# A change to a kernel

A Trainium2 kernel in raw Bass. Each change is traced through the code before it is run; then its result is given, and at the end why.

## The inputs

From the reference program:

~~~python
D_MODEL = 1024
BATCH = 1
SEQ = 512
DEPTH = 2
GRID_W = 64
CTX_LEN = 256
N_EVEN = (DEPTH + 1) // 2
N_ODD = DEPTH // 2
EPS = 1e-6
ML_HEADS = 4
ML_DK = 64
ML_DV = 128
ML_CHUNK = 64
SC_WIDTH = D_MODEL // 2
CONV_K = 3
HYB_SIZES = (ML_HEADS * ML_DK, ML_HEADS * ML_DK, ML_HEADS * ML_DV, ML_HEADS * ML_DV, 4 * ML_HEADS, SC_WIDTH, SC_WIDTH, SC_WIDTH)
HYB_IN = sum(HYB_SIZES)
HYB_OUT = ML_HEADS * ML_DV + SC_WIDTH
ATT_HEADS = 16
KV_HEADS = 4
HEAD_DIM = 64
ATT_IN = (ATT_HEADS + 2 * KV_HEADS) * HEAD_DIM
Q_BLOCK = 128
ROPE_THETA = 10000.0
MLP_HIDDEN = 4 * D_MODEL
MEM_LEN = 256
ROPE_THETA_2 = 500000.0
MLA_HEADS = 8
MLA_NOPE = 64
MLA_ROPE = 32
MLA_V = 64
MLA_Q_LORA = 384
MLA_KV_LORA = 256
DIFF_HEADS = 8
DIFF_D = 64
DIFF_ROT = DIFF_D // 4
MEM_HEADS = 4
MEM_HD = 128
N_BRANCH = 3
D_FF = 4 * D_MODEL
DEEPNORM_ALPHA = (2 * DEPTH) ** 0.25
DEEPNORM_BETA = (8 * DEPTH) ** -0.25
LN_EPS = 1e-5
MLA_OUT = MLA_HEADS * MLA_V
DIFF_QK = DIFF_HEADS * 2 * DIFF_D
def setup_inputs(seed=0):
    out = dict(first_inputs(seed))
    for name, value in second_inputs(seed + 1).items():
        if name != "x":
            out[name + "_2"] = value
    return out
def setup_inputs(seed=0):
    import zlib
    import numpy as np
    out = dict(_drawn_inputs(seed))
    spreads = {}
    factors = {'mlstm_norm_g': 5.931,
     'q_norm_g': 8.0,
     'k_norm_g': 8.0,
     'b_gate_2': 8.0,
     'mla_q_norm_2': 8.0,
     'mla_kv_norm_2': 8.0,
     'mla_w_uq_2': 3.527,
     'diff_lambda_2': 5.394,
     'diff_subln_2': 8.0}
    for name, (base, spread) in spreads.items():
        noise = np.random.default_rng([zlib.crc32(name.encode()), seed]).standard_normal(out[name].shape)
        drawn = base * np.exp(spread * noise) if base else spread * noise
        out[name] = __import__('jax').numpy.asarray(drawn.astype(out[name].dtype))
    for name, factor in factors.items():
        out[name] = (out[name] * factor).astype(out[name].dtype)
    return out
~~~

## The kernel

This version passes the check below. Parts that the changes do not touch are left out, as marked.

~~~python
from contextlib import ExitStack, contextmanager
import concourse.bass as bass
from concourse import mybir
F32, F32R, I32 = mybir.dt.float32, mybir.dt.float32r, mybir.dt.int32
ACT, ALU, AXX = mybir.ActivationFunctionType, mybir.AluOpType, mybir.AxisListType.X
P = 128
D, KT = 1024, 8
CTX, SEQ = 256, 512
TOK = CTX + SEQ
HALF = TOK // 2
X0 = CTX
EPS, LN_EPS = 1e-6, 1e-5
# ... lines 13 to 18 left out
WORDS = 1024
# ... lines 20 to 22 left out
class Count:
    def __init__(self, credit=0):
        self.base, self.k = credit, 0
    def next(self, n=1):
        self.k += n
        return self.base + self.k
# ... lines 29 to 34 stand in the diff
        self.at, self.count, self.uses = 0, Count(), [Count() for _ in range(4)]
    def take(self, pe):
        b = self.at % 4
        self.at += 1
        pe.wait_ge(self.free[b], self.uses[b].next())
        return b
    def look(self, eng):
        b = self.at % 4
        self.at += 1
        eng.wait_ge(self.done, self.count.next())
        return b
    def skip(self, n=1):
        self.at += n
        self.count.next(n)
@contextmanager
def repeat(eng, trips, tiles, n_tiles, counts=(), chain=None):
    shape = ((1, n_tiles),) if isinstance(n_tiles, int) else n_tiles
    if tiles.free is None:
        pairs = [(tiles.count, sum(t * n for t, n in shape))]
    else:
        pairs = [(tiles.uses[b], sum(t * ((n - b + 3) // 4) for t, n in shape)) for b in range(4)]
    pairs += list(counts)
    if chain:
        pairs.append((chain[1], chain[2]))
    starts = [(c.base, c.k) for c, _ in pairs]
    tiles.at = 0
    eng.sem_inc(tiles.entered, 1)
    with eng.Fori(0, trips) as i:
        for (c, s), (b, k) in zip(pairs, starts):
            c.base, c.k = b + k + i * s, 0
        yield i
        if chain:
            eng.wait_ge(chain[0], chain[1].base + chain[1].k)
            assert chain[1].k < chain[2], chain[1].k
            eng.sem_inc(chain[0], chain[2] - chain[1].k)
            chain[1].k = chain[2]
        for c, s in pairs:
            assert c.k == s, (c.k, s, [x is c for x, _ in pairs].index(True), len(pairs))
    tiles.at = 0
    for (c, s), (b, k) in zip(pairs, starts):
        c.base, c.k = b, k + trips * s
def build(nc, a, out, n_blocks, extra):
    with ExitStack() as ctx:
        def sb(name, shape, dt=F32):
            return ctx.enter_context(nc.sbuf_tensor(name, shape, dt))
        def sem(name):
            return ctx.enter_context(nc.semaphore(name))
        psum = ctx.enter_context(nc.psum_tensor("psum", [P, 8, 512], F32))
        X = sb("X", [P, KT, TOK])
        Hh, Hl = sb("Hh", [P, KT, TOK], F32R), sb("Hl", [P, KT, TOK], F32R)
        Gh, Gl = sb("Gh", [P, KT, TOK], F32R), sb("Gl", [P, KT, TOK], F32R)
        raw = sb("raw", [P, 2, WORDS])
        Wh, Wl = sb("Wh", [P, 2, WORDS], F32R), sb("Wl", [P, 2, WORDS], F32R)
        M = sb("M", [P, 4096])
        hand = sb("hand", [P, 2, 512])
        Ph, Pl = sb("Ph", [P, 2, 512], F32R), sb("Pl", [P, 2, 512], F32R)
        Qh, Ql = sb("Qh", [P, 512], F32R), sb("Ql", [P, 512], F32R)
        Kh, Kl = sb("Kh", [P, TOK], F32R), sb("Kl", [P, TOK], F32R)
        Vh, Vl = sb("Vh", [P, 6, P], F32R), sb("Vl", [P, 6, P], F32R)
        diag = sb("diag", [P, 4, P], F32R)
        S0, S1 = sb("S0", [P, 512]), sb("S1", [P, 512])
        tab = sb("tab", [P, 4 * SEQ])
        const = sb("const", [P, CONST_COLS])
        ident, ones, bones, rot0, rot1, rot2 = (const[:, i * P:(i + 1) * P] for i in range(6))
        groups_to_rows = const[:, 6 * P:6 * P + 2]
        onesr = sb("onesr", [P, P], F32R)
        vec = sb("vec", [P, NVEC])
        lvec = sb("lvec", [P, NLVEC])
        mod = sb("mod", [P, 12, KT, 2])
        sc = sb("sc", [P, 64])
        acol = sb("acol", [P, 2, 6, 4])
# ... lines 106 to 111 stand in the diff
        arow = M[:, 3328:4096]
        w_landed = [sem("w_landed0"), sem("w_landed1")]
        w_high, w_low = sem("w_high"), sem("w_low")
        tile_done = sem("tile_done")
        bank_free = [sem(f"bank_free{b}") for b in range(4)]
        acc_done, acc_free = sem("acc_done"), sem("acc_free")
        handed, hand_free = sem("handed"), sem("hand_free")
        v_chain, a_chain = sem("v_chain"), sem("a_chain")
        for_pe, for_act = sem("for_pe"), sem("for_act")
        loaded, layer_loaded, stored = sem("loaded"), sem("layer_loaded"), sem("stored")
        masks_loaded = sem("masks_loaded")
        ada_landed = [sem(f"ada_landed{s}") for s in range(4)]
        stage_landed = [sem(f"stage_landed{s}") for s in range(ADA_SLOTS)]
# ... lines 125 to 130 stand in the diff
        pe_program(nc, block, names, n_blocks)
        @block.sync
        def _(sp):
            sp.dma_start(const[:], a["const"]).then_inc(loaded, 16)
            sp.dma_start(vec[:], a["vec"]).then_inc(loaded, 16)
            for dst, src in ((X[:, :, 0:CTX], a["ctxT"].rearrange("(k p) t -> p k t", p=P)),
                             (X[:, :, X0:TOK], a["xT"].rearrange("(k p) t -> p k t", p=P))):
                sp.dma_start(dst, src).then_inc(loaded, 16)
# ... lines 139 to 143 left out
            for s in range(2):
                sp.dma_start(raw[:, s], a["wstream"][s, :, :]).then_inc(w_landed[s], 16)
            sp.wait_ge(*ada_read[ADA_FIRST - 1])
            sp.dma_start(M[:, 3072:3328], a["masks"]).then_inc(masks_loaded, 16)
            def load_weights(i, s):
                sp.wait_ge(w_low, 2 * i + s + 1)
                sp.dma_start(raw[:, s], a["wstream"][2 * i + s, :, :]).then_inc(w_landed[s], 16)
            staged = ADA_FIRST
            for n in range(2, 28):
                while staged < ADA_BLOCKS and staged - ADA_FIRST - ADA_SLOTS < 4 * (n - 2):
# ... lines 154 to 156 left out
                    sp.dma_start(stage[:, s], a["ada"][staged, :, :]).then_inc(stage_landed[s], 16)
# ... lines 158 to 164 left out
            sp.dma_start(out.rearrange("(k p) t -> p k t", p=P), X[:, :, X0:TOK]).then_inc(stored, 16)
            sp.wait_ge(stored, 16)
        @block.gpsimd
        def _(pool):
            pool.sem_inc(w_low, 2)
            with pool.Fori(0, n_blocks // 2) as i:
                for s in range(2):
# ... lines 172 to 175 left out
                    last.then_inc(w_low, 1)
        act_program(nc, block, names, n_blocks, extra)
        dve_program(nc, block, names, a, out)
VEC, LVEC = {}, {}
for table, items in ((VEC, (("cc", 16), ("ada_b", 96), ("n1g", 16), ("n2g", 16), ("gate_b", 4), ("mg", 4), ("conv_w", 12),
# ... lines 181 to 183 left out
    at = 0
# ... lines 185 to 189 left out
def parts_of(t0, n):
    for p0, pn, c in PARTS:
        lo, hi = max(t0, p0), min(t0 + n, p0 + pn)
        if lo < hi:
            yield lo, hi, c
ML_KEYS = {0: ((0, "f"), (1, "fb"), (0, "b")), 1: tuple((kt, "fb") for kt in range(6))}
def ml_range(group, kt, d):
    n = SEQ if group else CTX
    j = kt - 2 if group else kt
# ... lines 199 to 206 stand in the diff
PI_BELOW = 3.1415925
ROUND = 1.5 * 2 ** 23
def act_program(nc, block, v, n_blocks, extra):
    X, M, hand, raw, Wh, psum, vec, lvec, sc, tab = (v[n] for n in ("X", "M", "hand", "raw", "Wh", "psum", "vec", "lvec", "sc", "tab"))
    S0, S1, D32 = v["S0"], v["S1"], v["D32"]
    handed, hand_free, a_chain, for_act = v["handed"], v["hand_free"], v["a_chain"], v["for_act"]
    @block.scalar
    def _(act):
        tiles = Tiles(v["tile_done"], v["loops_entered"])
        blocks, landed = [0], [Count(), Count()]
        slots, given, wants, own = [0], Count(), Count(), Count()
        p_slot, pv = [0], Count()
        def next_weights():
            s = blocks[0] % 2
            blocks[0] += 1
            act.wait_ge(v["w_landed"][s], landed[s].next(16))
            act.activation(Wh[:, s], raw[:, s], ACT.Copy).then_inc(v["w_high"], 1)
        def give(src, func, n, p=slice(0, P), pieces=None, **kw):
            s = slots[0] % 2
            slots[0] += 1
            act.wait_ge(hand_free, given.next())
            if pieces is None:
                pieces = ((slice(0, n), src, kw),)
            for cols, one, k in pieces:
                last = act.activation(hand[p, s, cols], one, func, **k)
# ... lines 232 to 241 stand in the diff
            next_weights()
            return b
        def used_beside_ada(n, point):
            for _ in range(n):
                b = tiles.look(act)
# ... lines 247 to 254 left out
        def norm(segs, mean=False, squared=False):
            if mean:
                from_bank(tiles.look(act), segs[0][1], ACT.Copy, scale=1.0 / D)
            if not squared:
                act.wait_ge(for_act, wants.next())
# ... lines 260 to 262 left out
        def shifted_rms(segs, layer, which):
            shift = 0 if which == 0 else 3
            for i, (t0, n, k) in enumerate((t0, n, k) for t0, n in segs for k in range(KT)):
                act.wait_ge(for_act, wants.next())
# ... lines 267 to 269 left out
                last.then_inc(handed, 1)
        def shifted_layer_norm(bcol, to_h):
            for k in range(KT):
                act.wait_ge(for_act, wants.next())
# ... lines 274 to 276 left out
                act.activation(X[:, k, X0:TOK], T, ACT.Identity, bias=bias).then_inc(handed, 1)
# ... lines 278 to 287 left out
        def attend(nk, keys_per, scale, ahead=None):
            tiles.skip(4 * keys_per)
            if ahead:
                ahead()
            for kt in range(nk):
                b = tiles.look(act)
                act.wait_ge(v["acc_done"], pv.next())
                ps = p_slot[0] % 2
                p_slot[0] += 1
                act.activation(v["Ph"][:, ps], psum[:, b, :], ACT.Exp, scale=scale)
                act.activation(psum[:, b, :], psum[:, b, :], ACT.Exp, scale=scale).then_inc(handed, 1)
        def sums(*copies):
            act.wait_ge(v["acc_done"], pv.base + (pv.k + 2))
            for dst, src in copies:
                last = act.activation(S0[dst, :], src, ACT.Copy)
            last.then_inc(handed, 1)
# ... lines 304 to 314 left out
        norm(ALL_SEGS, squared=True)
# ... lines 316 to 327 left out
        for h in range(ML_HEADS):
            point = used_beside_ada(2, point)
            point = used_beside_ada(2, point)
            for group, n in ((0, CTX), (1, SEQ)):
# ... lines 332 to 348 left out
                act.wait_ge(for_act, wants.next())
# ... lines 350 to 368 left out
        act.wait_ge(for_act, wants.next())
# ... lines 370 to 389 left out
        act.wait_ge(for_act, wants.next())
        act.dma_start(M[:, 0:512].bitcast(I32), v["a"]["pos"]).then_inc(v["layer_loaded"], 16)
        for j in range(2):
            for t in (2 * j + 1, 2 * j):
                act.wait_ge(for_act, wants.next())
                act.activation(tab[:, t * 512:(t + 1) * 512], S0[:], ACT.Sin).then_inc(v["sines"], 1)
        act.wait_ge(for_act, wants.next())
# ... lines 397 to 409 stand in the diff
            bs = []
            for j in range(2 if paired else 1):
                b = used()
                from_bank(b, SEQ, ACT.Sigmoid, bias=lvec[:, LVEC["b_gate"] + i * KT + m + j:LVEC["b_gate"] + i * KT + m + j + 1])
# ... lines 414 to 417 left out
    for _ in range(6):
# ... lines 419 to 421 left out
        from_bank(tiles.look(act), SEQ, ACT.Sqrt, scale=1.0 / n, bias=sc[:, 60:61])
    with loop(4, 24, 2, 0, 0, 8):
        for _ in range(2):
            used(3)
            tiles.skip(1)
# ... lines 427 to 455 stand in the diff
            used()
            used()
            used()
            attend(2, 1, 128 ** -0.5)
    branch(2, True)
    for m in range(KT):
        used()
    norm(X_SEGS, mean=True)
    shifted_layer_norm(LVEC["ln1_b"], True)
# ... lines 465 to 470 stand in the diff
    psum, S0, S1, M, tab, diag, onesr = (v[n] for n in ("psum", "S0", "S1", "M", "tab", "diag", "onesr"))
    ones, bones, ident, rot0, rot1, rot2 = (v[n] for n in ("ones", "bones", "ident", "rot0", "rot1", "rot2"))
    @block.tensor
    def _(pe):
        tiles = Tiles(v["tile_done"], v["loops_entered"], v["bank_free"])
        n_block, low, ready, acc = [0], Count(2), Count(), Count()
        p_slot = [0]
        def weights(width=P):
            s = n_block[0] % 2
# ... lines 480 to 487 stand in the diff
            pe.matmul(dst, a[0], b[0], start=first, stop=False)
            pe.matmul(dst, a[0], b[1], start=False, stop=False)
            return pe.matmul(dst, a[1], b[0], start=False, stop=last)
        def project(w, cols, act, t0, n, per_k=None, ks=range(KT), m=P):
            b = tiles.take(pe)
            for k in ks:
                if per_k:
                    wait_ready(per_k)
                mm = mm3(psum[0:m, b, 0:n], (w[0][:, k, cols], w[1][:, k, cols]),
                         (act[0][:, k, t0:t0 + n], act[1][:, k, t0:t0 + n]), k == ks[0], k == ks[-1])
            mm.then_inc(v["tile_done"], 1)
        def project_tokens(w, cols, act_tile, token_tiles, ks=range(KT)):
            b = tiles.take(pe)
            n = cols.stop - cols.start
            for i, tt in enumerate(token_tiles):
                for k in ks:
                    mm = mm3(psum[:, b, i * n:(i + 1) * n], (act_tile(0, k, tt), act_tile(1, k, tt)),
                             (w[0][:, k, cols], w[1][:, k, cols]), k == ks[0], k == ks[-1])
            mm.then_inc(v["tile_done"], 1)
        def exact(dst_rows, n, lhsT, rhs):
            b = tiles.take(pe)
            pe.matmul(psum[0:dst_rows, b, 0:n], lhsT, rhs, start=True, stop=True).then_inc(v["tile_done"], 1)
        H, G = (Hh, Hl), (Gh, Gl)
# ... lines 511 to 528 left out
        def attend(rows, nk, keys_per, accs, wait_acc=True, ahead=None):
            width = nk * P // keys_per
            for qb in range(4):
                for c in range(keys_per):
                    b = tiles.take(pe)
                    pe.matmul(psum[:, b, 0:width], Qh[rows, qb * P:(qb + 1) * P], Kh[rows, c * width:(c + 1) * width],
                              start=True, stop=True).then_inc(v["tile_done"], 1)
# ... lines 536 to 538 left out
            def scores(kt):
                b = tiles.take(pe)
                keys = slice(kt * P, (kt + 1) * P)
                mm3(psum[:, b, :], (Kh[rows, keys], Kl[rows, keys]), (Qh[rows, :], Ql[rows, :]), True, False)
                pe.matmul(psum[:, b, :], onesr[:], diag[:].rearrange("p b q -> p (b q)"), start=False,
                          stop=True).then_inc(v["tile_done"], 1)
# ... lines 545 to 588 left out
                    mm.then_inc(v["tile_done"], 1)
# ... lines 590 to 596 left out
            mm.then_inc(v["tile_done"], 1)
# ... lines 598 to 616 left out
            mm.then_inc(v["tile_done"], 1)
# ... lines 618 to 640 left out
                def values(kt, d, count):
                    wait_ready()
                    s = p_slot[0] % 2
                    p_slot[0] += 1
                    j = "fb".index(d)
                    lo, hi, _ = ml_range(group, kt, d)
                    c, first, last = slice(lo, hi), d not in started, count
                    started.add(d)
                    mm3(psum[:, 4 + j, c], (Vh[:, kt, :], Vl[:, kt, :]), (Ph[:, s, c], Pl[:, s, c]), first, last)
                    pe.matmul(psum[:, 6 + j, c], onesr[:], Ph[:, s, c], start=first, stop=False)
                    pe.matmul(psum[:, 6 + j, c], onesr[:], Pl[:, s, c], start=False, stop=last).then_inc(v["acc_done"], 1)
# ... lines 652 to 657 left out
                            True, True).then_inc(v["tile_done"], 1)
# ... lines 659 to 707 left out
        for m in range(KT):
            w = weights()
            project(w, slice(0, P), G, X0, SEQ)
        stats(X_SEGS)
# ... lines 712 to 718 stand in the diff
            for m in range(6):
                w = weights()
                project(w, slice(0, P), H, X0, SEQ)
            wait_ready()
            exact(96, SEQ, rot1[0:96, 0:96], S0[0:96, :])
# ... lines 724 to 729 left out
            with loop(4, 24, 2, 2 * 7, 1):
                for e in range(2):
# ... lines 732 to 736 left out
                    for k in range(3):
                        mm = mm3(psum[0:96, b, :], (uq[0][:, k], uq[1][:, k]), cq[k], k == 0, k == 2)
                    mm.then_inc(v["tile_done"], 1)
                    b = tiles.take(pe)
                    out = psum[:, b, :].rearrange("p (a t) -> p a t", a=2)
                    for k in range(2):
                        mm = mm3(out, (ukv[0][:, k], ukv[1][:, k]), ckv[k], k == 0, k == 1)
                    mm.then_inc(v["tile_done"], 1)
                    project_tokens(ukv, slice(64, 128),
                                   lambda part, k, tt: H[part][:, 2 * k + tt // 2, (tt % 2) * P:(tt % 2 + 1) * P],
                                   range(4), range(2))
                    wait_ready()
                    exact(96, SEQ, rot1[0:96, 0:96], S0[0:96, :])
# ... lines 750 to 781 stand in the diff
                    w = weights()
                    project(w, slice(0, P), H, X0, SEQ)
                    w = weights()
                    project(w, slice(0, P), G, 0, CTX)
# ... lines 786 to 789 left out
            branch(2, (weights, project, wait_ready), H, G, True)
            for m in range(KT):
                w = weights()
                project(w, slice(0, P), G, X0, SEQ, per_k=1 if m == 0 else 0)
            stats(X_SEGS, mean=True)
# ... lines 795 to 800 stand in the diff
        for _ in range(2 if paired else 1):
            project(weights(), slice(0, P), H, X0, SEQ)
        if m == 0:
            wait_ready()
# ... lines 805 to 810 left out
def dve_program(nc, block, v, a, out):
    X, M, tab, hand, psum, S0, S1 = (v[n] for n in ("X", "M", "tab", "hand", "psum", "S0", "S1"))
    Hh, Hl, Gh, Gl, Kh, Kl, Qh, Ql, Vh, Vl, Ph, Pl = (v[n] for n in ("Hh", "Hl", "Gh", "Gl", "Kh", "Kl", "Qh", "Ql", "Vh", "Vl", "Ph", "Pl"))
    vec, lvec, mod, sc, ident, ones, diag, acol = (v[n] for n in ("vec", "lvec", "mod", "sc", "ident", "ones", "diag", "acol"))
    D32, selh, masks, arow = v["D32"], v["selh"], v["masks"], v["arow"]
    chain_sem = v["v_chain"]
    @block.vector
    def _(dve):
        tiles = Tiles(v["tile_done"], v["loops_entered"])
        chain, took, pv = Count(), Count(), Count()
        slot, p_slot = [0], [0]
        A = sc[:, 0:16]
        def do(ins):
            ins.then_inc(chain_sem, 1)
            dve.wait_ge(chain_sem, chain.next())
        def tt(dst, x, y, op):
            do(dve.tensor_tensor(dst, x, y, op))
        def ts(dst, x, s0, op0, s1=None, op1=None):
            do(dve.tensor_scalar(dst, x, s0, s1, op0, op1) if op1 else dve.tensor_scalar(dst, x, s0, None, op0))
        def stt(dst, x, s, y, op0, op1):
            do(dve.scalar_tensor_tensor(out=dst, in0=x, scalar=s, in1=y, op0=op0, op1=op1))
        def cp(dst, x):
            do(dve.tensor_copy(dst, x))
        def split(hi, lo, x):
            cp(hi, x)
            tt(lo, x, hi.bitcast(F32), ALU.subtract)
        def split_to(hi, lo, x):
            ts(hi, x, 1.0, ALU.mult)
            tt(lo, x, hi.bitcast(F32), ALU.subtract)
        def take(n, p=slice(0, P)):
            dve.wait_ge(v["handed"], took.next())
            s = slot[0] % 2
            slot[0] += 1
            return hand[p, s, 0:n]
        def give_back():
            dve.sem_inc(v["hand_free"], 1)
        def look():
            b = tiles.look(dve)
            return b
        def free(b):
            dve.sem_inc(v["bank_free"][b], 1)
        def for_pe():
# ... lines 853 to 860 stand in the diff
        def bank_rstd(dst, n):
            b = look()
            rstd_of(dst, n)
            free(b)
# ... lines 865 to 875 left out
        def rms(segs, layer, which, summed=False):
            shift, scale = (0, 1) if which == 0 else (3, 4)
            T = (tab[:, 0:SEQ], tab[:, SEQ:2 * SEQ])
# ... lines 879 to 886 left out
            for j, (t0, n) in enumerate(segs):
                for k in range(KT + 1):
# ... lines 889 to 893 left out
                    if k > 0:
                        dve.wait_ge(v["handed"], took.next())
# ... lines 896 to 899 left out
        def layer_norm(gcol, bcol, to_h):
# ... lines 901 to 921 left out
            T = lambda k: M[:, k * SEQ:(k + 1) * SEQ]
# ... lines 923 to 967 left out
        def attend(nk, keys_per, ahead=None):
# ... lines 969 to 1000 left out
        def reciprocal_sums():
            dve.wait_ge(v["handed"], took.next())
            do(dve.reciprocal(S0[:], S0[:]))
# ... lines 1004 to 1007 left out
            dve.sem_inc(v["acc_free"], 1)
# ... lines 1009 to 1012 left out
        def values(b, dst, n_tiles, width):
            split(Vh[:, dst:dst + n_tiles, 0:width], Vl[:, dst:dst + n_tiles, 0:width],
                  psum[:, b, 0:n_tiles * width].rearrange("p (a d) -> p a d", d=width))
            free(b)
        dve.wait_ge(v["loaded"], 64)
        dve.sem_inc(v["acc_done"], 2)
        dve.sem_inc(v["acc_free"], 1)
# ... lines 1020 to 1094 left out
        for h in range(ML_HEADS):
# ... lines 1096 to 1112 left out
            for group, g0, n in ((0, 0, CTX), (1, X0, SEQ)):
# ... lines 1114 to 1132 left out
                T = tab[:, 0:n]
# ... lines 1134 to 1146 left out
                dve.sem_inc(v["acc_free"], 1)
# ... lines 1148 to 1203 left out
        with loop(4, 68, 30, 24, links=544) as g:
# ... lines 1205 to 1270 left out
        for_act()
        dve.wait_ge(v["layer_loaded"], 48)
        for k in range(KT):
            half = M[:, k * CTX:(k + 1) * CTX]
# ... lines 1275 to 1281 stand in the diff
                tt(sc[0:64, 16 + j:17 + j], lvec[0:64, lam + 2 * j:lam + 2 * j + 1], lvec[0:64, lam + 2 * j + 1:lam + 2 * j + 2], ALU.mult)
            for_pe()
            b = look()
            neg_lam, gain = sc[:, 18:19], sc[:, 19:20]
# ... lines 1286 to 1314 left out
            T, R = M[:, 5 * SEQ:6 * SEQ], (M[:, 6 * SEQ:7 * SEQ], M[:, 7 * SEQ:8 * SEQ])
# ... lines 1316 to 1347 left out
            def branch(n, paired):
                for_pe()
                step = 2 if paired else 1
                for m in range(0, KT, step):
                    gates = [look() for _ in range(step)]
                    for j in range(step):
                        b = look()
                        dst = M[:, (m + j) * SEQ:(m + j + 1) * SEQ]
                        if n == 0:
                            tt(dst, psum[:, b, :], take(SEQ), ALU.mult)
                        else:
                            tt(S0[:], psum[:, b, :], take(SEQ), ALU.mult)
                            tt(dst, dst, S0[:], ALU.add)
                        give_back()
# ... lines 1362 to 1416 stand in the diff
                    b = look()
                    split(Qh[:], Ql[:], psum[:, b, :])
                    free(b)
                    b = look()
# ... lines 1421 to 1428 left out
                    dve.sem_inc(v["acc_free"], 1)
# ... lines 1430 to 1437 left out
                free(b)
            layer_norm(LVEC["ln1_g"], LVEC["ln1_b"], True)
            ts(X[:, :, X0:TOK], X[:, :, X0:TOK], ALPHA, ALU.mult)
            mlp(X_SEGS, None)
# ... lines 1442 to 1447 stand in the diff
def weight_blocks(w):
    import numpy as np
    def block(m, cols, rows=slice(None), width=P):
        part = m[rows, cols:cols + width]
# ... lines 1452 to 1456 left out
    def mlp(w1, w2):
# ... lines 1458 to 1596 left out
~~~

## The check

Each version is built for the chip and then run in the instruction-level simulator with its race detector on. The run must end, and the outputs must be finite and agree with the reference within bounds. A version can fail by a data race, a semaphore race, a deadlock, NaN or inf, wrong values, a read of memory that it has not written, or a refusal by the build. The simulator fills memory that was never written with NaN and refuses most reads of bytes that still belong to an earlier tile.

## Change 1, to the kernel above

~~~diff
--- before.py
+++ after.py
@@ -29,6 +29,20 @@
 def ada_tiles(point):
     q = ADA_FIRST // 2 + point
     return (point > 0 and q - 1 < ADA_BLOCKS // 2) + (q < ADA_BLOCKS // 2)
+class DiffCounts:
+    def __init__(self):
+        self.scored, self.exps_done, self.maxima_ready, self.combined = Count(), Count(), Count(), Count()
+        self.high_done, self.low_ready, self.raw_done, self.turned_ready = Count(), Count(), Count(), Count()
+        self.operands_ready, self.values_ready = Count(), Count()
+        self.output_done, self.roots_done, self.diag_ready, self.scaled = Count(), Count(), Count(), Count()
+    def per_layer(self, engine):
+        if engine == "pe":
+            return [(self.exps_done, 32), (self.combined, 32), (self.low_ready, 8), (self.raw_done, 24),
+                    (self.operands_ready, 8), (self.values_ready, 8), (self.output_done, 8), (self.diag_ready, 8)]
+        if engine == "act":
+            return [(self.maxima_ready, 32), (self.turned_ready, 16), (self.scaled, 8)]
+        return [(self.scored, 64), (self.exps_done, 32), (self.high_done, 64), (self.raw_done, 24),
+                (self.output_done, 8), (self.roots_done, 8)]
 class Tiles:
     def __init__(self, done, entered, free=None):
         self.done, self.entered, self.free = done, entered, free
@@ -106,6 +120,7 @@
         silu = sb("silu", [P, KT, 32])
         ada_sum = sb("ada_sum", [P, 2, 2 * P])
         stage = sb("stage", [P, ADA_SLOTS, WORDS])
+        soft = sb("soft", [P, 12])
         D32 = tab[:, 1280:1536].rearrange("p (d t) -> p d t", d=2)
         selh = tab[:, 1536:1664]
         masks = M[:, 3072:3328].rearrange("p (d t) -> p d t", d=2)
@@ -125,6 +140,10 @@
         ada_used, ada_summed = sem("ada_used"), sem("ada_summed")
         x_final, loops_entered = sem("x_final"), sem("loops_entered")
         layer_used, rows_done, sines = sem("layer_used"), sem("rows_done"), sem("sines")
+        scored, exps_done, maxima_ready, combined = sem("scored"), sem("exps_done"), sem("maxima_ready"), sem("combined")
+        high_done, low_ready, raw_done, turned_ready = sem("high_done"), sem("low_ready"), sem("raw_done"), sem("turned_ready")
+        operands_ready, values_ready = sem("operands_ready"), sem("values_ready")
+        output_done, roots_done, diag_ready, scaled = sem("output_done"), sem("roots_done"), sem("diag_ready"), sem("scaled")
         block = ctx.enter_context(nc.Block())
         ada_read = []
         names = dict(locals())
@@ -199,8 +218,9 @@
     if j < 0:
         return 0, n, None
     return (P * j, n, P * j) if d == "f" else (0, P * (j + 1), P * j)
-SECOND_READY = 13 + 4 * 14 + 1 + 8 * 12 + 1 + 1 + 2 * 8 + 1 + KT + 2 + 8 + 4 * 8 + 2
-SECOND_TILES = ((1, 10), (4, 24), (1, 39), (3, 44), (1, 37), (2, 18), (1, 26), (4, 16), (1, 2))
+DIFF_TILES = 6 + 8 * 13 - 2 - 6 + 2
+SECOND_READY = 13 + 4 * 14 + 1 + 1 + 2 * 8 + 1 + KT + 2 + 8 + 4 * 8 + 2
+SECOND_TILES = ((1, 10), (4, 24), (1, 16 + DIFF_TILES + 16), (2, 18), (1, 26), (4, 16), (1, 2))
 MASKED = -1.0e30
 TWO_PI = 6.283185307179586
 TWO_PI_PARTS = (6.28125, 0.0019350051879882812, 3.019916050561733e-07)
@@ -232,10 +252,10 @@
             last.then_inc(handed, 1)
         def from_bank(b, n, func, p=slice(0, P), **kw):
             give(psum[p, b, 0:n], func, n, p, **kw)
-        def loop(trips, n_tiles, n_blocks, n_hand, n_wants, n_pv=0):
+        def loop(trips, n_tiles, n_blocks, n_hand, n_wants, n_pv=0, more=()):
             assert n_blocks % 2 == 0 and n_hand % 2 == 0
             counts = [(landed[0], 8 * n_blocks), (landed[1], 8 * n_blocks), (given, n_hand), (wants, n_wants), (pv, n_pv)]
-            return repeat(act, trips, tiles, n_tiles, counts)
+            return repeat(act, trips, tiles, n_tiles, counts + list(more))
         def used(n=1):
             for _ in range(n):
                 b = tiles.look(act)
@@ -397,13 +417,17 @@
         act.dma_start(M[:, 0:2048].rearrange("p (k t) -> p k t", t=CTX),
                       v["a"]["memT"].rearrange("(k p) t -> p k t", p=P)).then_inc(v["layer_loaded"], 16)
         act.wait_ge(v["layer_loaded"], 48)
-        with loop(2, SECOND_TILES, 162, 192 - 104, 2 + 2 * KT + 7, 104) as l:
+        act.sem_inc(v["exps_done"], 2)
+        diff_counts = DiffCounts()
+        with loop(2, SECOND_TILES, 162, 192 - 104 - 8, 2 + 2 * KT, 40, diff_counts.per_layer("act")) as l:
             act.wait_ge(v["layer_used"], 1 + l)
             act.dma_start(lvec[:], v["a"]["lvec"][l, :, :]).then_inc(v["layer_loaded"], 16)
             act.wait_ge(v["layer_loaded"], 64 + 16 * l)
-            second_act(act, v, tiles, used, give, from_bank, loop, norm, mlp, attend, sums, shifted_layer_norm, wants)
+            second_act(act, v, tiles, used, give, from_bank, loop, norm, mlp, attend, sums, shifted_layer_norm, wants,
+                       next_weights, diff_counts)
         last_weights()
-def second_act(act, v, tiles, used, give, from_bank, loop, norm, mlp, attend, sums, shifted_layer_norm, wants):
+def second_act(act, v, tiles, used, give, from_bank, loop, norm, mlp, attend, sums, shifted_layer_norm, wants,
+               next_weights, diff_counts):
     lvec, sc, psum = v["lvec"], v["sc"], v["psum"]
     def branch(i, paired):
         for m in range(0, KT, 2 if paired else 1):
@@ -427,29 +451,7 @@
             attend(4, 1, 96 ** -0.5)
         sums((slice(0, 64), psum[64:128, 4, :]), (slice(64, 128), psum[64:128, 5, :]))
     branch(0, True)
-    def sub_norm():
-        from_bank(tiles.look(act), SEQ, ACT.Sqrt, scale=1.0 / 128, bias=sc[:, 61:62])
-    def diff_head(first=False, last=False):
-        def ahead(c):
-            if c == 0 and not first:
-                sub_norm()
-            if not last:
-                used()
-            if c == 0 and not first:
-                act.wait_ge(v["for_act"], wants.next())
-        used()
-        tiles.skip(2)
-        for c in range(2):
-            attend(4, 1, 64 ** -0.5, lambda: ahead(c))
-        sums((slice(0, 64), psum[0:64, 5, :]), (slice(64, 128), psum[64:128, 7, :]))
-    used()
-    used()
-    diff_head(first=True)
-    with loop(3, 44, 6, 2, 2, 16):
-        for _ in range(2):
-            diff_head()
-    diff_head(last=True)
-    sub_norm()
+    diff_act(act, v, tiles, next_weights, diff_counts)
     branch(1, False)
     with loop(2, 18, 6, 0, 0, 4):
         for _ in range(2):
@@ -465,6 +467,82 @@
     mlp(X_SEGS)
     norm(X_SEGS, mean=True)
     shifted_layer_norm(LVEC["ln2_b"], False)
+def diff_act(act, v, tiles, next_weights, counts):
+    psum, X, stage, soft, S0, S1 = (v[n] for n in ("psum", "X", "stage", "soft", "S0", "S1"))
+    Hh, Gh, Kh, Qh, Vh = (v[n] for n in ("Hh", "Gh", "Kh", "Qh", "Vh"))
+    def halves(x):
+        return x.rearrange("p (a t) -> p a t", t=CTX)
+    def exps(n):
+        s, j = n % 3, n % 2
+        act.wait_ge(v["maxima_ready"], counts.maxima_ready.next())
+        for c in range(2):
+            last = act.activation(stage[:, s, c * SEQ:(c + 1) * SEQ], psum[:, 4 + 2 * j + c, :], ACT.Exp,
+                                  bias=soft[:, 4 * j + c:4 * j + c + 1], accum_out=soft[:, 4 * j + 2 + c:4 * j + 3 + c])
+        last.then_inc(v["exps_done"], 1)
+    def take_raw(c, scale=1.0):
+        b = tiles.look(act)
+        act.activation(X[:, 2 * c:2 * c + 2, 0:CTX], halves(psum[:, b, :]), ACT.Copy, scale=scale).then_inc(v["raw_done"], 1)
+        next_weights()
+    def high_weights(qt):
+        b = tiles.look(act)
+        act.activation(Hh[:, qt // 2:KT:2, qt % 2 * P:(qt % 2 + 1) * P], psum[:, b, :].rearrange("p (a q) -> p a q", q=P),
+                       ACT.Copy).then_inc(v["high_done"], 1)
+    def high_turned(c):
+        act.wait_ge(v["turned_ready"], counts.turned_ready.next())
+        act.activation(halves((Qh[:], Kh[:, 0:SEQ])[c]), X[:, 2 * c:2 * c + 2, 0:CTX], ACT.Copy).then_inc(v["high_done"], 1)
+    def high_values(b):
+        act.activation(Vh[:, 0:4, :], psum[:, b, :].rearrange("p (a d) -> p a d", d=P), ACT.Copy).then_inc(v["high_done"], 1)
+    def output():
+        b = tiles.look(act)
+        act.activation(S0[:], psum[:, b, :], ACT.Copy)
+        act.activation(S1[:], psum[:, b, :], ACT.Square).then_inc(v["output_done"], 1)
+    def roots():
+        b = tiles.look(act)
+        act.activation(soft[:, 8:12], psum[:, b, 0:4], ACT.Sqrt, scale=1.0 / P, bias=v["sc"][:, 61:62]).then_inc(v["roots_done"], 1)
+    def high_output(head):
+        act.wait_ge(v["scaled"], counts.scaled.next())
+        act.activation(Gh[:, head, X0:TOK], S0[:], ACT.Copy).then_inc(v["high_done"], 1)
+    take_raw(0, 64 ** -0.5)
+    take_raw(1)
+    tiles.skip(2)
+    high_turned(0)
+    take_raw(3)
+    high_turned(1)
+    high_values(tiles.look(act))
+    for h in range(8):
+        more, before = h < 7, h > 0
+        exps(4 * h)
+        exps(4 * h + 1)
+        if more:
+            take_raw(0, 64 ** -0.5)
+        if before:
+            roots()
+        high_weights(0)
+        exps(4 * h + 2)
+        if more:
+            take_raw(1)
+        if before:
+            tiles.skip(1)
+        high_weights(1)
+        if before:
+            high_output(h - 1)
+        exps(4 * h + 3)
+        if more:
+            tiles.skip(2)
+        high_weights(2)
+        if more:
+            high_turned(0)
+            take_raw(3)
+            high_turned(1)
+        high_weights(3)
+        if more:
+            b = tiles.look(act)
+        output()
+        if more:
+            high_values(b)
+    roots()
+    tiles.skip(1)
+    high_output(7)
 def pe_program(nc, block, v, n_blocks):
     Hh, Hl, Gh, Gl, Wh, Wl = (v[n] for n in ("Hh", "Hl", "Gh", "Gl", "Wh", "Wl"))
     Ph, Pl, Qh, Ql, Kh, Kl, Vh, Vl = (v[n] for n in ("Ph", "Pl", "Qh", "Ql", "Kh", "Kl", "Vh", "Vl"))
@@ -480,8 +558,8 @@
             n_block[0] += 1
             pe.wait_ge(v["w_low"], low.next())
             return tuple(w[:, s].rearrange("p (k m) -> p k m", m=width) for w in (Wh, Wl))
-        def loop(trips, n_tiles, n_blocks, n_ready, n_acc=0):
-            return repeat(pe, trips, tiles, n_tiles, [(low, n_blocks), (ready, n_ready), (acc, n_acc)])
+        def loop(trips, n_tiles, n_blocks, n_ready, n_acc=0, more=()):
+            return repeat(pe, trips, tiles, n_tiles, [(low, n_blocks), (ready, n_ready), (acc, n_acc)] + list(more))
         def wait_ready(n=1):
             pe.wait_ge(v["for_pe"], ready.next(n))
         def mm3(dst, a, b, first, last):
@@ -712,7 +790,8 @@
         wait_ready(KT)
         mlp(X_SEGS)
         wait_ready()
-        with loop(2, SECOND_TILES, 162, SECOND_READY, 4 + 8 + 4):
+        diff_counts = DiffCounts()
+        with loop(2, SECOND_TILES, 162, SECOND_READY, 4 + 4, diff_counts.per_layer("pe")):
             wait_ready()
             exact(P, 2, ones[0:64, :], v["sc"][0:64, 16:18])
             wait_ready(KT)
@@ -750,32 +829,7 @@
                     wait_ready()
                     attend(slice(0, 96), 4, 1, (4 + e,), e == 0)
             branch(0, (weights, project, wait_ready), H, G, True)
-            def diff_project():
-                w = weights()
-                project(w, slice(0, P), H, X0, SEQ)
-            def diff_head(first=False, last=False):
-                def ahead(c):
-                    if c == 0 and not first:
-                        exact(P, SEQ, ones, S1[:])
-                    if not last:
-                        diff_project()
-                w = weights()
-                project_tokens(w, slice(0, P), lambda part, k, tt: H[part][:, k, X0 + tt * P:X0 + (tt + 1) * P], range(4))
-                for c in range(2):
-                    exact(P, SEQ, rot2, v["X"][:, 2 * c:2 * c + 2, 0:CTX])
-                wait_ready(1 if first else 2)
-                for c in range(2):
-                    attend(slice(64 * c, 64 * c + 64), 4, 1, (4 + 2 * c, 5 + 2 * c), c == 0, lambda: ahead(c))
-            diff_project()
-            diff_project()
-            wait_ready()
-            diff_head(first=True)
-            with loop(3, 44, 6, 24, 2):
-                for _ in range(2):
-                    diff_head()
-            diff_head(last=True)
-            wait_ready()
-            exact(P, SEQ, ones, S1[:])
+            diff_pe(pe, v, tiles, weights, project, mm3, exact, diff_counts)
             branch(1, (weights, project, wait_ready), H, G, False)
             with loop(2, 18, 6, 2 * 4, 2):
                 for _ in range(2):
@@ -795,6 +849,88 @@
             wait_ready(KT)
             mlp(X_SEGS)
             stats(X_SEGS, mean=True)
+def diff_pe(pe, v, tiles, weights, project, mm3, exact, counts):
+    psum, X, stage, S1, hand = (v[n] for n in ("psum", "X", "stage", "S1", "hand"))
+    Hh, Hl, Qh, Ql, Kh, Kl, Vh, Vl = (v[n] for n in ("Hh", "Hl", "Qh", "Ql", "Kh", "Kl", "Vh", "Vl"))
+    ones, ident, rot2 = v["ones"], v["ident"], v["rot2"]
+    def scores(n):
+        j, q = n % 2, slice(n % 4 * P, (n % 4 + 1) * P)
+        pe.wait_ge(v["exps_done"], counts.exps_done.next())
+        for i, (x, y) in enumerate(((Qh, Kh), (Qh, Kl), (Ql, Kh))):
+            for c in range(2):
+                rows = slice(64 * c, 64 * c + 64)
+                mm = pe.matmul(psum[:, 4 + 2 * j + c, :], x[rows, q], y[rows, 0:SEQ], start=i == 0, stop=i == 2)
+                if i == 2:
+                    mm.then_inc(v["scored"], 1)
+    def turned_weights(n):
+        b = tiles.take(pe)
+        pe.wait_ge(v["combined"], counts.combined.next())
+        for kt in range(4):
+            mm = pe.transpose(psum[:, b, kt * P:(kt + 1) * P], stage[:, n % 3, kt * P:(kt + 1) * P], ident)
+        mm.then_inc(v["tile_done"], 1)
+    def rotated(c):
+        pe.wait_ge(v["raw_done"], counts.raw_done.next())
+        exact(P, SEQ, rot2, X[:, 2 * c:2 * c + 2, 0:CTX])
+    def turned_values():
+        b = tiles.take(pe)
+        pe.wait_ge(v["raw_done"], counts.raw_done.next())
+        for tt in range(4):
+            mm = pe.transpose(psum[:, b, tt * P:(tt + 1) * P], X[:, 6 + tt // 2, tt % 2 * P:(tt % 2 + 1) * P], ident)
+        mm.then_inc(v["tile_done"], 1)
+    def output():
+        b = tiles.take(pe)
+        pe.wait_ge(v["values_ready"], counts.values_ready.next())
+        pe.wait_ge(v["low_ready"], counts.low_ready.next())
+        dst = psum[:, b, :].rearrange("p (a t) -> p a t", a=2)
+        for kt in range(4):
+            mm = mm3(dst, (Vh[:, kt, :], Vl[:, kt, :]), tuple(x[:, 2 * kt:2 * kt + 2, 0:CTX] for x in (Hh, Hl)), kt == 0, kt == 3)
+        mm.then_inc(v["tile_done"], 1)
+    def square_sums():
+        b = tiles.take(pe)
+        pe.wait_ge(v["output_done"], counts.output_done.next())
+        for qt in range(4):
+            mm = pe.matmul(psum[:, b, qt:qt + 1], S1[:, qt * P:(qt + 1) * P], ones[:, 0:1], start=True, stop=True)
+        mm.then_inc(v["tile_done"], 1)
+    def spread_roots():
+        pe.wait_ge(v["diag_ready"], counts.diag_ready.next())
+        exact(P, SEQ, ones, hand[:, 0, :])
+    def next_projection():
+        project(weights(), slice(0, P), (Hh, Hl), X0, SEQ)
+    next_projection()
+    next_projection()
+    rotated(0)
+    rotated(1)
+    next_projection()
+    turned_values()
+    for h in range(8):
+        more, before = h < 7, h > 0
+        pe.wait_ge(v["operands_ready"], counts.operands_ready.next())
+        scores(4 * h)
+        scores(4 * h + 1)
+        if more:
+            next_projection()
+        if before:
+            square_sums()
+        turned_weights(4 * h)
+        scores(4 * h + 2)
+        if more:
+            next_projection()
+        if before:
+            spread_roots()
+        turned_weights(4 * h + 1)
+        scores(4 * h + 3)
+        if more:
+            rotated(0)
+            rotated(1)
+        turned_weights(4 * h + 2)
+        if more:
+            next_projection()
+        turned_weights(4 * h + 3)
+        if more:
+            turned_values()
+        output()
+    square_sums()
+    spread_roots()
 def branch(i, tools, H, G, paired):
     weights, project, wait_ready = tools
     for m in range(0, KT, 2 if paired else 1):
@@ -853,8 +989,8 @@
             dve.sem_inc(v["for_pe"], 1)
         def for_act():
             dve.sem_inc(v["for_act"], 1)
-        def loop(trips, n_tiles, n_hand, n_pv=0, links=512):
-            return repeat(dve, trips, tiles, n_tiles, [(took, n_hand), (pv, n_pv)], (chain_sem, chain, links))
+        def loop(trips, n_tiles, n_hand, n_pv=0, links=512, more=()):
+            return repeat(dve, trips, tiles, n_tiles, [(took, n_hand), (pv, n_pv)] + list(more), (chain_sem, chain, links))
         def rstd_of(dst, n, p=slice(0, P)):
             do(dve.reciprocal(dst, take(n, p)))
             give_back()
@@ -1275,7 +1411,8 @@
             split(Gh[:, k, 0:CTX], Gl[:, k, 0:CTX], half)
         for_pe()
         dve.sem_inc(v["layer_used"], 1)
-        with loop(2, SECOND_TILES, 192 + 4 + 8 + 2 * KT, 8 * 4 + 16 * 4 + 4 * 2, links=8192) as l:
+        diff_counts = DiffCounts()
+        with loop(2, SECOND_TILES, 192 + 4 + 2 * KT - 72, 8 * 4 + 4 * 2, links=8192, more=diff_counts.per_layer("dve")) as l:
             dve.wait_ge(v["layer_loaded"], 64 + 16 * l)
             lam = LVEC["lam"]
             for j in range(2):
@@ -1362,55 +1499,7 @@
                         free(b)
                         free(gates[j])
             branch(0, True)
-            *raw, turned = (X[:, 2 * c:2 * c + 2, 0:CTX] for c in range(3))
-            halves = lambda x: x.rearrange("p (a t) -> p a t", t=CTX)
-            def take_raw(c):
-                b = look()
-                cp(raw[c], halves(psum[:, b, :]))
-                free(b)
-            def sub_norm(head):
-                bank_rstd(S1[:], SEQ)
-                stt(S0[:], S0[:], gain, S1[:], ALU.mult, ALU.mult)
-                split_to(Gh[:, head, X0:TOK], Gl[:, head, X0:TOK], S0[:])
-            def diff_head(before=None, last=False):
-                def ahead(c):
-                    if c == 0 and before is not None:
-                        sub_norm(before)
-                        for_act()
-                    if not last:
-                        take_raw(c)
-                values(look(), 0, 4, P)
-                for c, (hi, lo) in enumerate(((Qh[:], Ql[:]), (Kh[:, 0:SEQ], Kl[:, 0:SEQ]))):
-                    b = look()
-                    tt(turned, halves(psum[:, b, :]), halves(sinD), ALU.mult)
-                    free(b)
-                    tt(raw[c], raw[c], halves(cosD), ALU.mult)
-                    tt(raw[c], raw[c], turned, ALU.add)
-                    split(halves(hi), halves(lo), raw[c])
-                for_pe()
-                for c in range(2):
-                    attend(4, 1, lambda: ahead(c))
-                reciprocal_sums()
-                ts(S0[64:128, :], S0[64:128, :], neg_lam[64:128, :], ALU.mult)
-                for r in (0, 64):
-                    rows = slice(r, r + 64)
-                    tt(S1[rows, :], psum[rows, 4, :], S0[0:64, :], ALU.mult)
-                for r in (0, 64):
-                    rows = slice(r, r + 64)
-                    tt(hand[rows, slot[0] % 2, :], psum[rows, 6, :], S0[64:128, :], ALU.mult)
-                dve.sem_inc(v["acc_free"], 1)
-                tt(S0[:], S1[:], hand[:, slot[0] % 2, :], ALU.add)
-                tt(S1[:], S0[:], S0[:], ALU.mult)
-                for_pe()
-            take_raw(0)
-            take_raw(1)
-            for_pe()
-            diff_head()
-            with loop(3, 44, 20, 16) as i:
-                for e in range(2):
-                    diff_head(2 * i + e)
-            diff_head(KT - 2, last=True)
-            sub_norm(KT - 1)
+            diff_dve(dve, v, look, free, do, tt, ts, stt, (sinD, cosD), neg_lam, gain, diff_counts)
             branch(1, False)
             with loop(2, 18, 4, 4) as i:
                 for e in range(2):
@@ -1442,6 +1531,126 @@
             layer_norm(LVEC["ln2_g"], LVEC["ln2_b"], False)
             dve.sem_inc(v["layer_used"], 1)
         finish()
+def diff_dve(dve, v, look, free, do, tt, ts, stt, tables, neg_lam, gain, counts):
+    psum, X, stage, soft, S0, ident = (v[n] for n in ("psum", "X", "stage", "soft", "S0", "ident"))
+    Hh, Hl, Gh, Gl, Kh, Kl, Qh, Ql, Vh, Vl = (v[n] for n in ("Hh", "Hl", "Gh", "Gl", "Kh", "Kl", "Qh", "Ql", "Vh", "Vl"))
+    def halves(x):
+        return x.rearrange("p (a t) -> p a t", t=CTX)
+    sinD, cosD = (halves(x) for x in tables)
+    turned = X[:, 4:6, 0:CTX]
+    diag = v["hand"][:, 0, :].rearrange("p (b q) -> p b q", q=P)
+    def maxima(n):
+        j = n % 2
+        dve.wait_ge(v["scored"], counts.scored.next(2))
+        dve.tensor_reduce(soft[:, 4 * j:4 * j + 2], psum[:, 4 + 2 * j:6 + 2 * j, :], AXX, ALU.max,
+                          negate=True).then_inc(v["maxima_ready"], 1)
+    def combine(n):
+        s, j = n % 3, n % 2
+        dve.wait_ge(v["exps_done"], counts.exps_done.next())
+        over = soft[:, 4 * j + 2:4 * j + 4]
+        do(dve.reciprocal(over, over))
+        tt(over[:, 1:2], over[:, 1:2], neg_lam, ALU.mult)
+        first, second = stage[:, s, 0:SEQ], stage[:, s, SEQ:2 * SEQ]
+        ts(first, first, over[:, 0:1], ALU.mult)
+        dve.scalar_tensor_tensor(out=first, in0=second, scalar=over[:, 1:2], in1=first, op0=ALU.mult,
+                                 op1=ALU.add).then_inc(v["combined"], 1)
+    def high():
+        dve.wait_ge(v["high_done"], counts.high_done.next())
+    def low_weights(qt, b):
+        high()
+        at = (slice(None), slice(qt // 2, KT, 2), slice(qt % 2 * P, (qt % 2 + 1) * P))
+        tt(Hl[at], psum[:, b, :].rearrange("p (a q) -> p a q", q=P), Hh[at].bitcast(F32), ALU.subtract)
+        free(b)
+        if qt == 3:
+            dve.sem_inc(v["low_ready"], 1)
+    def raw_taken(b):
+        dve.wait_ge(v["raw_done"], counts.raw_done.next())
+        free(b)
+    def rotate(c, b):
+        raw = X[:, 2 * c:2 * c + 2, 0:CTX]
+        tt(turned, halves(psum[:, b, :]), sinD, ALU.mult)
+        free(b)
+        tt(raw, raw, cosD, ALU.mult)
+        tt(raw, raw, turned, ALU.add)
+        dve.sem_inc(v["turned_ready"], 1)
+    def low_turned(c):
+        high()
+        hi, lo = ((Qh[:], Ql[:]), (Kh[:, 0:SEQ], Kl[:, 0:SEQ]))[c]
+        tt(halves(lo), X[:, 2 * c:2 * c + 2, 0:CTX], halves(hi).bitcast(F32), ALU.subtract)
+    def low_values(b):
+        high()
+        tt(Vl[:, 0:4, :], psum[:, b, :].rearrange("p (a d) -> p a d", d=P), Vh[:, 0:4, :].bitcast(F32), ALU.subtract)
+        free(b)
+        dve.sem_inc(v["values_ready"], 1)
+    def diag_of_roots(b):
+        dve.wait_ge(v["roots_done"], counts.roots_done.next())
+        free(b)
+        roots = soft[:, 8:12]
+        do(dve.reciprocal(roots, roots))
+        dve.tensor_tensor(diag, ident.unsqueeze(1).broadcast_to([P, 4, P]), roots.unsqueeze(2).broadcast_to([P, 4, P]),
+                          ALU.mult).then_inc(v["diag_ready"], 1)
+    def scale_output(b):
+        stt(S0[:], S0[:], gain, psum[:, b, :], ALU.mult, ALU.mult)
+        free(b)
+        dve.sem_inc(v["scaled"], 1)
+    def low_output(head):
+        high()
+        tt(Gl[:, head, X0:TOK], S0[:], Gh[:, head, X0:TOK].bitcast(F32), ALU.subtract)
+    def operands_complete():
+        dve.sem_inc(v["operands_ready"], 1)
+    raw_taken(look())
+    raw_taken(look())
+    rotate(0, look())
+    low_turned(0)
+    rotate(1, look())
+    raw_taken(look())
+    low_turned(1)
+    operands_complete()
+    low_values(look())
+    for h in range(8):
+        more, before = h < 7, h > 0
+        maxima(4 * h)
+        maxima(4 * h + 1)
+        combine(4 * h)
+        combine(4 * h + 1)
+        if more:
+            raw_taken(look())
+        if before:
+            diag_of_roots(look())
+        low_weights(0, look())
+        maxima(4 * h + 2)
+        if more:
+            raw_taken(look())
+        combine(4 * h + 2)
+        if before:
+            scale_output(look())
+        low_weights(1, look())
+        maxima(4 * h + 3)
+        if more:
+            query, key = look(), look()
+            rotate(0, query)
+        if before:
+            low_output(h - 1)
+        low_weights(2, look())
+        if more:
+            rotate(1, key)
+            low_turned(0)
+        combine(4 * h + 3)
+        if more:
+            raw_taken(look())
+            low_turned(1)
+            operands_complete()
+        low_weights(3, look())
+        if more:
+            values = look()
+        b = look()
+        dve.wait_ge(v["output_done"], counts.output_done.next())
+        free(b)
+        if more:
+            low_values(values)
+    diag_of_roots(look())
+    scale_output(look())
+    low_output(7)
 def columns(x):
     import numpy as np
     return np.ascontiguousarray(x).reshape(-1, P).T
~~~

### Trace

1. Hunks in order.
 - `DiffCounts`: fourteen `Count()` objects and per-engine trip sums.
 - `soft` [P,12] in SBUF, 48 bytes per partition.
 - Fourteen semaphores.
 - `DIFF_TILES`, `SECOND_READY`, `SECOND_TILES`: loop totals.
 - ACT `loop` gains `more`; `act.sem_inc(v["exps_done"], 2)`; new hand and pv totals; the old diff heads go, `diff_act` comes (stage, soft, X scratch, S0, S1, Hh, Gh, Qh, Kh, Vh).
 - PE: `loop`, totals, `diff_pe` (banks 4 to 7 for scores, 0 to 3 for tiles, hand slot 0 read).
 - DVE: `loop`, totals, `diff_dve` (soft, stage, the low halves, hand slot 0 written).

2. Do the tile totals agree? The PE prologue takes 2 projections, 2 `rotated`, 1 projection and 1 `turned_values`: 6. A middle head takes 3 projections, `square_sums`, 4 `turned_weights`, `spread_roots`, 2 `rotated`, `turned_values`, `output`: 13. Head 0 lacks two (11), head 7 lacks six (7), and the tail adds 2. 6+11+78+7+2 = 104, and `DIFF_TILES` is 6+104-2-6+2 = 104.

3. Do the lookers walk the tiles in that order? A middle head on PE is proj0, squares, tw0, proj1, spread, tw1, rot0, rot1, tw2, proj3, tw3, turned values, output. ACT goes `take_raw(0)`, `roots`, `high_weights(0)`, `take_raw(1)`, skip 1, `high_weights(1)`, skip 2, `high_weights(2)`, `take_raw(3)`, `high_weights(3)`, look, `output`. DVE looks 13 times in the same order. All match.

4. Hand counts: the old heads gave 8 times through `sub_norm`, and ACT drops 8. DVE dropped 64 from `attend`, 8 from `reciprocal_sums` and 8 from `bank_rstd`: 80. The old total is 192+4+8+16 = 220 and the new one 140. That agrees, and the slot parity stays even. Weight blocks per layer stay 3+7*3 = 24, in the order q, k, v.

5. Hand slot 0 as `diag`: could ACT overwrite it while PE reads? ACT writes no hand slot inside `diff_act`, and `high_output(7)` waits for `scaled`, which DVE raises after looking at the last spread tile. The next give therefore follows the read.

6. X scratch: `take_raw(3)` writes `X[:, 6:8, 0:CTX]`, which PE transposes after `raw_done` reaches 3 in the prologue. `take_raw(0)` of the next projection waits for a tile that PE starts after `operands_ready`, which DVE raises after `low_turned(1)`. The raw block is not rewritten under its readers.

7. Query operands: `high_turned(0)` overwrites `Qh` in head h after `exps(4h+3)`. That step waits for `maxima_ready`, hence for `scored` of the head's fourth query tile. PE has finished with `Qh` and `Ql` by then.

8. `exps_done` has three parties. ACT raises it by 2 before the loop (`act.sem_inc(v["exps_done"], 2)`) and by 1 at the end of each `exps(n)`. After `exps(n)` completes its value is n+3. PE waits in `scores(n)` for `counts.exps_done.next()`, from a `Count()` with base 0: n+1. With n = 0 and 1 the credit passes; with n = 2 it asks for 3, which is `exps(0)` complete. That suits PE, since banks 4+2j and 5+2j have two slots.

9. DVE waits on the same semaphore in `combine(n)`: `dve.wait_ge(v["exps_done"], counts.exps_done.next())`. Is its counter offset by the credit? `DiffCounts.__init__` makes `self.exps_done` with plain `Count()`, credit 0, for all engines, and `dve_program` builds it as `DiffCounts()`. `repeat` only adds `i * s` to base and k. So `combine(0)` asks for 1, `combine(1)` for 2, `combine(2)` for 3. The value is 2 before any exponential has run. The wait in `combine(n)` proves `exps(n-2)`, while `exps(n)` would need n+3. Compare `low = Count(2)` on PE, which carries the credit of `pool.sem_inc(w_low, 2)`.

10. Does any other line order `combine(0)` after `exps(0)`? DVE runs `maxima(0)`, `maxima(1)`, `combine(0)`. The `maxima` calls wait for `scored` 2 and 4, which PE raises for scores 0 and 1 without any ACT exponential. `maxima` itself raises `maxima_ready`, from DVE to ACT, the wrong direction. The next tile look comes after `combine(1)`. Nothing remains.

11. The accesses left unordered: `combine(0)` does `do(dve.reciprocal(over, over))` on `soft[:, 2:4]`, which `exps(0)` writes through `accum_out=soft[:, 4 * j + 2 + c:...]`. It then reads and overwrites `stage[:, 0, 0:SEQ]`, which `exps(0)` writes. The Trainium skill's architecture page says engines run in parallel and synchronize only through semaphores, so different queues give no order. In the middle, `combine(4h+2)` waits for 4h+3, which means `exps(4h)`; `exps(4h+2)` is still not covered unless a tile look happens to cover it. The looks before it are `low_weights(0)` and a projection, neither of which covers `exps(4h+2)`.

12. Consequence in time: ACT starts `exps(0)` after `maxima(0)` and runs two 512-column activations; DVE spends `maxima(1)` meanwhile and then goes straight on. `soft[:, 3]` may well be unwritten at the reciprocal. With the race detector on, the unordered pair is there on every schedule, whether or not the timing happens to be benign.

13. Remaining places: `maxima(n+2)` rewrites `soft[:, 4j:4j+2]` after `scored`, which PE ordered behind `exps(n)`. Operands are legal: the DVE `tensor_reduce` takes one PSUM input, and `low_weights` and `scale_output` each take one PSUM and one SBUF tensor. `soft` is small. The value of ADA_SLOTS, needed for `n % 3`, stands in a left-out line.

14. Weighing: the bookkeeping of tiles, blocks and hand slots closes. The DVE count for `exps_done` is two short, so `combine` touches `soft` and `stage` with no order against ACT's write. The expected first report is a data race on those buffers, certain on every schedule; a NaN from unwritten accumulators is the secondary possibility.

Verdict before the run: it fails with a data race (chance of passing: 4 in 100).

### Result

The version read memory that it had not written, or went out of bounds.

~~~text
RuntimeError: Attempt to read data for sbuf tensor soft (id: 38) accessed memory that's partially uninitialized
~~~

## Trying a fix

Steps 9 to 12 found it: `combine(0)` asks `exps_done` for 1 while the credit of 2 already stands, so its reciprocal reads `soft[:, 2:4]` before it is fully written, the partially uninitialized tensor `soft` (id: 38) of the message. Only the vector counter needs the credit; PE's two-slot wait must stay.

~~~diff
--- before.py
+++ after.py
@@ -1413,4 +1413,5 @@
         dve.sem_inc(v["layer_used"], 1)
         diff_counts = DiffCounts()
+        diff_counts.exps_done.base = 2
         with loop(2, SECOND_TILES, 192 + 4 + 2 * KT - 72, 8 * 4 + 4 * 2, links=8192, more=diff_counts.per_layer("dve")) as l:
             dve.wait_ge(v["layer_loaded"], 64 + 16 * l)
~~~

`combine(n)` now asks for n+3, the value after `exps(n)`, and `repeat` carries the base of 2 through both layers while the sum of 32 stays. The stronger wait closes no cycle: ACT issues `exps(4h+3)` before `high_weights(2)` and needs nothing from that combine. The remaining risk is a second fault hidden by the early stop, in a left-out line or in the handover of scratch buffers; the printed counts and orders close, so passing is likely. Chance of passing: 84 in 100.

The patched version passed the check.

The pass confirms that counting the credit of 2 on DVE orders `combine(n)` behind `exps(n)`, on the simulator only, since the patched version was not run on a chip. The patch cures the fault. It gives up no intended overlap: PE keeps its two-slot wait, and the new softmax order stays whole. The message names `soft` but no instruction, so the reciprocal of `combine(0)` is the likely reader, not a proven one. The printed lines show no other wait for data whose counter omits a credit.

## Why change 1 failed

One semaphore serves two meanings here: for PE a count says "slot free", for DVE it says "data ready", and only the first may spend the credit that ACT raises before the loop.

Before the change the vector side waited for its sums on `handed`: `reciprocal_sums` called `took.next()` before it inverted `S0`, and no printed line raises a credit on `handed`. The Trainium skill's architecture page says engines synchronize only through semaphores, so a chip could also read stale or unwritten sums (not run).

The trace in hindsight. Steps 8 to 10 reached the cause; step 14 ranked its symptom wrongly. It put "a data race" first and left the unwritten accumulators as "the secondary possibility", although step 12 had noted that `soft[:, 3]` "may well be unwritten". Nothing was checked about which report comes first. The code shows that no earlier line writes `soft[:, 2:4]`: `maxima(0)` fills columns 0 and 1, and only `exps(0)` fills 2 and 3 before `combine(0)` is due. In the first head of the first layer, an early read therefore meets unwritten bytes.

Step 11 is also wrong about `combine(4h+2)`. For h below 7, the second `raw_taken(look())` waits for `raw_done` from `take_raw(1)`, which ACT issues after `exps(4h+2)` on a queue the Trainium skill's PSUM page calls strict FIFO. Among those calls, `combine(30)` alone lacks that cover. `combine(4h)` and `combine(4h+1)` were uncovered in every head; in the patched version each of them waits for its own exponentials.

To carry over. Where a semaphore starts with a credit for slot reuse, check that a consumer waiting for the data adds that credit to its count, or that another wait orders it behind the data. If the bytes have no earlier writer and the early read comes before the write, rank an unwritten read ahead of a race.
